# A change to a kernel

A Trainium2 kernel in raw Bass. Each change is traced through the code before it is run; then its result is given, and at the end why.

## The inputs

From the reference program:

~~~python
D_MODEL = 2048
BATCH = 1
SEQ = 256
DEPTH = 2
HEAD_DIM = 128
HEADS_PER_MIXER = D_MODEL // HEAD_DIM // 4
D_MIX = 4 * HEADS_PER_MIXER * HEAD_DIM
Q_BLOCK = 128
GRID_W = 64
NORM_EPS = 1e-6
ROPE_THETA = 10000.0
A_HEADS = HEADS_PER_MIXER
A_HALF = HEAD_DIM // 2
B_HEADS = HEADS_PER_MIXER
B_Q_RANK = 512
B_KV_RANK = 256
B_NOPE = 128
B_ROPE = 64
B_V = HEAD_DIM
C_HEADS = HEADS_PER_MIXER
C_KV_HEADS = C_HEADS // 2
D_HEADS = HEADS_PER_MIXER
D_PATTERNS = ((128, 1), (512, 4), (2048, 16))
D_PAD = max(w // 2 for w, _ in D_PATTERNS)
REL_BUCKETS = 32
REL_MAX_DIST = 1024
REL_HEADS = A_HEADS + D_HEADS
FFN_HIDDEN = -(-(8 * D_MODEL) // (3 * 256)) * 256
A_W = A_HEADS * HEAD_DIM
C_QW = C_HEADS * HEAD_DIM
C_KVW = C_KV_HEADS * HEAD_DIM
D_W = D_HEADS * HEAD_DIM
IN_SIZES = (A_W, A_W, A_W, B_Q_RANK, B_KV_RANK, B_ROPE, C_QW, C_KVW, C_KVW, D_W, D_W, D_W)
IN_COLS = sum(IN_SIZES)
SPLIT_POINTS = tuple(sum(IN_SIZES[:i + 1]) for i in range(len(IN_SIZES) - 1))
def setup_inputs(seed: int = 0) -> dict:
    key = jax.random.key(seed)
    ks = jax.random.split(key, 18)
    f32 = jnp.float32
    def nrm(k, shape, scale):
        return jax.random.normal(k, shape, f32) * scale
    def gain(k, shape):
        return 1.0 + 0.02 * jax.random.normal(k, shape, f32)
    return {
        'x': nrm(ks[0], (BATCH, SEQ, D_MODEL), 1.0),
        'rel_bias': nrm(ks[1], (REL_BUCKETS, REL_HEADS), 0.5),
        'norm_mix_pre': gain(ks[2], (DEPTH, D_MODEL)),
        'norm_mix_post': gain(ks[3], (DEPTH, D_MODEL)),
        'norm_ffn_pre': gain(ks[4], (DEPTH, D_MODEL)),
        'norm_ffn_post': gain(ks[5], (DEPTH, D_MODEL)),
        'w_in': nrm(ks[6], (DEPTH, D_MODEL, IN_COLS), D_MODEL ** -0.5),
        'diff_lambda': nrm(ks[7], (DEPTH, 4, A_HALF), 0.1),
        'diff_subln': gain(ks[8], (DEPTH, HEAD_DIM)),
        'mla_q_norm': gain(ks[9], (DEPTH, B_Q_RANK)),
        'mla_kv_norm': gain(ks[10], (DEPTH, B_KV_RANK)),
        'mla_w_uq': nrm(ks[11], (DEPTH, B_Q_RANK, B_HEADS * (B_NOPE + B_ROPE)), B_Q_RANK ** -0.5),
        'mla_w_ukv': nrm(ks[12], (DEPTH, B_KV_RANK, B_HEADS * (B_NOPE + B_V)), B_KV_RANK ** -0.5),
        'gqa_q_norm': gain(ks[13], (DEPTH, HEAD_DIM)),
        'gqa_k_norm': gain(ks[14], (DEPTH, HEAD_DIM)),
        'w_out': nrm(ks[15], (DEPTH, D_MIX, D_MODEL), D_MIX ** -0.5),
        'w_gate_up': nrm(ks[16], (DEPTH, D_MODEL, 2 * FFN_HIDDEN), D_MODEL ** -0.5),
        'w_down': nrm(ks[17], (DEPTH, FFN_HIDDEN, D_MODEL), FFN_HIDDEN ** -0.5),
    }
def setup_inputs(seed=0):
    import zlib
    import numpy as np
    out = dict(_drawn_inputs(seed))
    spreads = {}
    factors = {'norm_ffn_post': 3.565,
     'diff_subln': 8.936,
     'mla_q_norm': 8.0,
     'mla_kv_norm': 8.0,
     'gqa_q_norm': 8.0,
     'gqa_k_norm': 8.0}
    for name, (base, spread) in spreads.items():
        noise = np.random.default_rng([zlib.crc32(name.encode()), seed]).standard_normal(out[name].shape)
        drawn = base * np.exp(spread * noise) if base else spread * noise
        out[name] = jnp.asarray(drawn.astype(out[name].dtype))
    for name, factor in factors.items():
        out[name] = (out[name] * factor).astype(out[name].dtype)
    return out
~~~

## The kernel

This version passes the check below. Parts that the changes do not touch are left out, as marked.

~~~python
from contextlib import ExitStack
import numpy as np
import concourse.bass as bass
from concourse import mybir
from concourse.alu_op_type import AluOpType as ALU
F32 = mybir.dt.float32
F32R = mybir.dt.float32r
ACT = mybir.ActivationFunctionType
AX_X = mybir.AxisListType.X
P = 128
LAYERS, D, SEQ = 2, 2048, 256
TT = SEQ // P
# ... lines 13 to 15 left out
SLAB = 2048
CH = 512
# ... lines 18 to 21 left out
Q_RANK, KV_RANK, NOPE, ROPE = 512, 256, 128, 64
C_HEADS, C_KV = 4, 2
IN_ORDER = ((B_CQ, 512), (B_CKV, 320), (C_Q, 512), (C_K, 512),
            (A_Q, 512), (A_K, 512), (A_V, 512), (D_Q, 512), (D_K, 512), (D_V, 512))
MLA_SIZE = (2048, 1024, 1024, 1024)
GU_CHUNKS, DN_SLABS = 22, 44
FRONT = [("in", c, j, IN_ORDER[c][1]) for c in range(4) for j in range(4)]
# ... lines 29 to 34 left out
S_GU = len(FRONT)
S_DN = S_GU + 4 * GU_CHUNKS
SLABS = S_DN + DN_SLABS
SIZE = [MLA_SIZE[f[1]] if f[0] == "mla" else 4 * f[3] for f in FRONT]
ENDS = [("in", c) for c in range(4)] + [("mla", j) for j in range(4)] + [("in", c) for c in range(4, 10)]
ENDS += [("out", c) for c in range(4)]
C_GU = len(ENDS)
C_DN = C_GU + GU_CHUNKS
CHUNKS = C_DN + 4
ORDER = {e: n for n, e in enumerate(ENDS)}
def last_slab(chunk):
    return max(s for s, f in enumerate(FRONT) if f[:2] == chunk)
ENDED = {last_slab(e): e for e in ENDS}
G_MIX, G_FFN, G_CQ, G_CKV, G_SUB, LAM0, ONE_LAM0 = 0, 16, 32, 36, 38, 39, 40
N_COLS = 41
G_CQN, G_CKN = 41, 41 + P
N_SMALL = 41 + 2 * P
# ... lines 52 to 64 left out
def build(nc, x_d, w_in, w_mla, w_out, w_gu, w_dn, small_d, gqa_d, post_mix, post_ffn, lam_d, rel_d,
          onehot_d, lncount_d, ident_d, rope_d, axial_d, out_d):
    ctx = ExitStack()
    with ctx:
        def sb(name, shape, dt=F32):
            return ctx.enter_context(nc.sbuf_tensor(name, shape, dt))
        def sem(name):
            return ctx.enter_context(nc.semaphore(name))
        ps = ctx.enter_context(nc.psum_tensor("ps", [P, 8, CH], F32))
# ... lines 74 to 82 left out
        w_hi = sb("w_hi", [P, 2, SLAB], F32R)
        w_lo = sb("w_lo", [P, 2, SLAB], F32R)
        bias = sb("bias", [P, 8, SEQ + P])
        c_hi = sb("c_hi", [P, 6, SEQ], F32R)
        c_lo = sb("c_lo", [P, 6, SEQ], F32R)
# ... lines 88 to 98 left out
        ident = sb("ident", [P, P])
        rope = sb("rope", [P, TT, 2, 32])
        axial = sb("axial", [P, 2, TT, 2, 32])
        small_all = sb("small_all", [P, LAYERS, N_SMALL])
        small = sb("small", [P, N_SMALL])
        lam_in = work[:, 0:LAYERS * 256].rearrange("p (l f d) -> p l f d", l=LAYERS, f=4)
# ... lines 105 to 107 left out
        lam_all = sb("lam_all", [P, LAYERS])
        lam = sb("lam", [P, 1])
        gsub = sb("gsub", [P, 1])
# ... lines 111 to 137 left out
        oh_s = tmp[0:32, 0:512]
        rel_s = tmp[0:32, 512:520]
        lnc_s = tmp[0:8, 1024:1536]
# ... lines 141 to 143 left out
        kvb = y[:, :, 768:1792]
        loaded = [sem("loaded0"), sem("loaded1")]
        hi_done = sem("hi_done")
# ... lines 147 to 153 stand in the diff
        rel_mm, rel_sum, rel_out, rel_in = sem("rel_mm"), sem("rel_sum"), sem("rel_out"), sem("rel_in")
        y_g1, y_g0 = sem("y_g1"), sem("y_g0")
        set_up = sem("set_up")
        lam_v, lam_a = sem("lam_v"), sem("lam_a")
        params = sem("params")
        hx_tr, hx_hi, hx_lo = sem("hx_tr"), sem("hx_hi"), sem("hx_lo")
        xsq, rs_ok = sem("xsq"), sem("rs_ok")
        post_load = sem("post_load")
        y_sq, y_sum, rsy_ok = sem("y_sq"), sem("y_sum"), sem("rsy_ok")
        sq_b, sq_c, ss_b, ss_c = sem("sq_b"), sem("sq_c"), sem("ss_b"), sem("ss_c")
        brs_ok, kpe_ok, c_ok, bq_ok = sem("brs_ok"), sem("kpe_ok"), sem("c_ok"), sem("bq_ok")
        ct_tr, ct_hi, ct_lo = sem("ct_tr"), sem("ct_hi"), sem("ct_lo")
        t_done, t_out = sem("t_done"), sem("t_out")
        s_done, m_ok, e_done, p_ok = sem("s_done"), sem("m_ok"), sem("e_done"), sem("p_ok")
# ... lines 168 to 173 stand in the diff
        mix_hi, mix_lo = sem("mix_hi"), sem("mix_lo")
# ... lines 175 to 181 stand in the diff
        def qkv_of(g, h, t):
            if g == "B":
                q = qb[:, t, h * (NOPE + ROPE):h * (NOPE + ROPE) + NOPE]
# ... lines 185 to 188 left out
        def scale_of(g):
            return {"A": 64, "B": NOPE + ROPE, "C": P, "D": P}[g] ** -0.5
        def slab_view(buf, slot, kts, cols):
# ... lines 192 to 211 stand in the diff
            def s_slot(s):
                return s % 2 if isinstance(s, int) else s_par[0]
            s_par = [0]
            def stream(la, w, base, count, first, per_layer):
                with sp.Fori(0, count // 2) as i:
# ... lines 217 to 220 left out
            with sp.Fori(0, LAYERS) as la:
# ... lines 222 to 225 left out
                at = 0
# ... lines 227 to 233 left out
            for c in range(4):
                sp.wait_ge(x_ready, 4 + LAYERS * 8 - 4 + c + 1)
                sp.dma_start(out_d[:, :, c * CH:(c + 1) * CH].rearrange("t p n -> p t n"),
                             x[:, :, c * CH:(c + 1) * CH]).then_inc(stored, 16)
            sp.wait_ge(stored, 64)
        @block.gpsimd
        def _(pool):
# ... lines 241 to 243 left out
            def link(ins):
                own[0] += 1
                ins.then_inc(pool_own, 1)
                pool.wait_ge(pool_own, layer[0] * POOL_OWN + own[0])
            def rstd(out, mean, var, n):
                link(g.tensor_tensor(var, mean, eps_row[:, 0:n], ALU.add))
                return g.tensor_tensor(out, var, mhalf[:, 0:n], ALU.pow)
            for buf, value in ((mhalf[:], -0.5), (eps_row[:], EPS), (inv_head[:], 1.0 / P),
# ... lines 252 to 265 stand in the diff
            src = bass.AP(rel_rows.tensor, P - 1, [[REL - 1, P], [P * REL, 8], [1, SEQ + P]])
            g.dma_start(bias[:], src).then_inc(rel_in, 16)
# ... lines 268 to 277 stand in the diff
                tl = tmp[:].rearrange("p (t n) -> p t n", t=TT)
                pool.wait_ge(acc_free, la * CHUNKS + ORDER["in", 1] + 3)
                g.tensor_tensor(tl, lat, lat, ALU.mult).then_inc(sq_b, 1)
                pool.wait_ge(ss_b, la + 1)
                link(g.tensor_tensor(bmean[:], bss[:], inv_rank[:], ALU.mult))
# ... lines 283 to 299 left out
                g.sem_inc(kpe_ok, 1)
                pool.wait_ge(acc_free, la * CHUNKS + ORDER["mla", 1] + 3)
# ... lines 302 to 306 left out
                g.sem_inc(bq_ok, 1)
                cqk = qkv[:, :, C_Q:C_Q + 768]
                pool.wait_ge(acc_free, la * CHUNKS + ORDER["in", 3] + 3)
                link(g.tensor_tensor(tl, cqk, cqk, ALU.mult))
                g.sem_inc(sq_c, 1)
# ... lines 312 to 321 left out
                for t in range(TT):
                    pair = cqk[:, t, :].rearrange("p (h f w d) -> p h f w d", f=2, w=2, d=32)
# ... lines 324 to 326 left out
                g.sem_inc(c_ok, 1)
                pool.wait_ge(ao_ss, la + 1)
                link(g.tensor_tensor(amean[:], ass[:], inv_head[:, 0:8], ALU.mult))
                rstd(ars[:], amean[:], avar[:], 8).then_inc(ao_rs, 1)
                pool.wait_ge(y_sum, la * 2 + 1)
                g.tensor_tensor(rsy[:], ysum[:], mhalf[:, 0:TT], ALU.pow).then_inc(rsy_ok, 1)
                pool.wait_ge(xsq, la * 2 + 2)
# ... lines 334 to 339 stand in the diff
        def _(act):
            a = nc.scalar
            la_ = [0]
            def hi(s, size=SLAB):
                k, par = s
                act.wait_ge(loaded[par], (la_[0] * (SLABS // 2) + k) * 16 + 16)
                act.wait_ge(used, (la_[0] * (SLABS // 2) + k) * 2 + (par + 1))
                a.activation(w_hi[:, par, 0:size], raw[:, par, 0:size], ACT.Copy).then_inc(hi_done, 1)
# ... lines 348 to 353 stand in the diff
                        last = a.activation(h_hi[:, k, :], ps[:, 4 + b % 4, kk * SEQ:(kk + 1) * SEQ],
                                            ACT.Copy, scale=small[:, col + k:col + k + 1])
                    last.then_inc(hx_hi, 1)
                act.wait_ge(x_ready, la_[0] * 8 + (4 * n + 4))
                if n == 1:
                    act.dma_start(gpost, post_ffn[bass.ds(la_[0], 1), :].to_broadcast([P, D])).then_inc(post_load, 16)
                for t in range(TT):
# ... lines 361 to 368 stand in the diff
                        act.wait_ge(y_g1, before)
                    a.activation(tmp[:, t * CH:(t + 1) * CH], ps[:, banks + t, :], ACT.Square, scale=D ** -0.5,
                                 accum_out=yss[:, t, quarter]).then_inc(y_sq, 1)
            def front_hi(s):
                hi((s // 2, s % 2), SIZE[s] if s < S_GU else SLAB)
# ... lines 374 to 380 stand in the diff
                if chunk == ("mla", 0):
                    act.wait_ge(brs_ok, la + 1)
                act.wait_ge(used, la * SLABS + (last_slab(chunk) + 3))
                for t in range(TT):
                    if kind == "in":
                        at, n = IN_ORDER[c]
                        dst, scale = qkv[:, t, at:at + n], rs[:, t:t + 1]
                    else:
                        n = (512, 256, 512, 512)[c]
                        at = (0, 512, 0, 512)[c]
# ... lines 391 to 394 left out
            def attend(half, late):
                la = la_[0]
                if not late:
                    if half == 2 * S_OUT:
                        act.wait_ge(used, la * SLABS + (S_OUT + 2))
# ... lines 400 to 411 left out
                    if (i := unit(half, TURN)) is not None:
                        act.wait_ge(pt_done, la * NU + (i + 1))
                        a.activation(PT, ps[:, 6 + 1, :], ACT.Copy).then_inc(pt_out, 1)
                        if i == NU - 1:
                            act.dma_start(gpost, post_mix[bass.ds(la, 1), :].to_broadcast([P, D])).then_inc(post_load, 16)
# ... lines 417 to 425 left out
                if (i := unit(half, EXP)) is not None:
                    g, h = UNITS[i]
                    act.wait_ge(m_ok, la * NU + (i + 1))
                    for m in range(2 if g == "A" else 1):
                        for t in range(TT):
                            cols = slice(t * SEQ, (t + 1) * SEQ)
# ... lines 432 to 436 left out
                if (i := unit(half, OUT)) is not None:
                    g, h = UNITS[i]
                    act.wait_ge(o_done, la * NU + (i + 1))
                    o = ps[:, 7, 0:SEQ]
# ... lines 441 to 443 left out
                    else:
                        dst = qkv[:, :, A_Q + h * P:A_Q + (h + 1) * P] if g == "A" else heads_out[:, h]
# ... lines 446 to 465 stand in the diff
                    if s >= 1:
                        front_hi(s + 1)
# ... lines 468 to 476 left out
                def gu_chunk(n, par, turn):
# ... lines 478 to 490 left out
                    act.wait_ge(used, la * SLABS + n * 4 + (S_GU + 6))
# ... lines 492 to 497 left out
                def turned(n, par):
                    act.wait_ge(ht_tr, la * GU_CHUNKS + n + 1)
                    dst = big[:, bass.ds(n * 512, 512)]
                    a.activation(dst, ps[:, 4 + par, :], ACT.Copy).then_inc(ht_out, 1)
                def hid_hi(j, par):
                    src = big[:, bass.ds(j * 512, 512)]
                    a.activation(c_hi[:, 2 * par:2 * par + 2, :].rearrange("p k n -> p (k n)"), src,
                                 ACT.Copy).then_inc(hid_hi_ok, 1)
# ... lines 506 to 511 left out
                def dn(k, par):
                    act.wait_ge(used, (la * (SLABS // 2) + (S_DN // 2) + k) * 2 + (par + 1))
                act.wait_ge(ht_out, la * GU_CHUNKS + (GU_CHUNKS + 2))
                for half in range(2):
                    with act.Fori(0, 10) as i:
                        for par in range(2):
# ... lines 518 to 531 stand in the diff
            la_ = [0]
            def split_product(out, k, t, w, wl, first, last, hh=h_hi, hl=h_lo):
                cols = slice(t * P, (t + 1) * P)
                t_.matmul(out, hh[:, k, cols], w, start=first, stop=False)
                t_.matmul(out, hh[:, k, cols], wl, start=False, stop=False)
# ... lines 537 to 549 stand in the diff
                                                 slab_view(w_lo, j % 2, 4, CH)[:, kk, :],
                                                 kt == 0, kt == KT - 1)
                    last.then_inc(used, 1)
                    if j == 1 and middle:
# ... lines 554 to 563 stand in the diff
                        for t in range(TT):
                            k = 2 * b + kk
                            last = turn(ps[:, 4 + b % 4, kk * SEQ + t * P:kk * SEQ + (t + 1) * P],
                                        x[:, t, k * P:(k + 1) * P])
                    last.then_inc(hx_tr, 1)
# ... lines 569 to 579 stand in the diff
                        pe.wait_ge(t_out, la * NU + i)
                    if g == "D" and h >= 2:
                        pe.wait_ge(ao_lo, la * 2 + (h - 1))
                    if h == 0:
                        ready = {"B": ("mla", 3), "C": ("in", 3), "A": ("in", 5), "D": ("in", 8)}[g]
                        pe.wait_ge(acc_free, la * CHUNKS + (ORDER[ready] + 3))
# ... lines 586 to 590 left out
                    for t in range(TT):
# ... lines 592 to 594 left out
                        if g == "B":
                            at = h * (NOPE + ROPE) + NOPE
# ... lines 597 to 622 left out
                def outputs(i):
                    g, h = UNITS[i]
                    pe.wait_ge(pt_out, la * NU + i + 1)
                    if g in "AD" and h == 0:
                        pe.wait_ge(acc_free, la * CHUNKS + (ORDER["in", 6 if g == "A" else 9] + 3))
# ... lines 628 to 638 left out
                def steps(half):
# ... lines 640 to 654 left out
                    if half == LATENT_AT:
                        pe.wait_ge(acc_free, la * CHUNKS + (ORDER["in", 1] + 3))
                        for b in range(3):
                            for kk in range(2):
                                for t in range(TT):
                                    k = 2 * b + kk
                                    last = turn(ps[:, 4 + b, kk * SEQ + t * P:kk * SEQ + (t + 1) * P],
                                                qkv[:, t, B_CQ + k * P:B_CQ + (k + 1) * P])
                            last.then_inc(ct_tr, 1)
                for s, (kind, c, j, n) in enumerate(FRONT):
                    steps(2 * s)
# ... lines 666 to 673 stand in the diff
                        if j == 3:
                            pe.wait_ge(o_out, la * NU + NU)
# ... lines 676 to 679 left out
                    slab_ready(s // 2, s % 2)
                    kts = SIZE[s] // n
                    k0 = (0, 0, 4, 4)[c] if kind == "mla" else 4 * j
                    total = {"mla": kts}.get(kind, KT)
# ... lines 684 to 689 stand in the diff
                        for t in range(TT):
                            kt = kk if kind == "mla" else k0 + kk
                            last = split_product(ps[:, 2 * (order % 2) + t, 0:n], k0 + kk, t,
                                                 slab_view(w_hi, s % 2, kts, n)[:, kk, :],
# ... lines 694 to 700 stand in the diff
                    for kk in range(2):
                        for t in range(TT):
                            last = turn(ps[:, 4 + par, kk * SEQ + t * P:kk * SEQ + (t + 1) * P],
                                        act_tile[:, par, t, kk * P:(kk + 1) * P])
# ... lines 705 to 728 stand in the diff
                    if half == 1:
                        pe.wait_ge(ht_out, la * GU_CHUNKS + (GU_CHUNKS + 2))
                    dn_slab(k, 0, half, True, False)
                    if half == 0:
                        hid_turn(21, 1)
                    dn_slab(k, 1, half, False, False)
# ... lines 735 to 742 stand in the diff
            la_ = [0]
            own = [0]
            def link(ins):
                own[0] += 1
                ins.then_inc(dve_own, 1)
                dve.wait_ge(dve_own, la_[0] * DVE_OWN + own[0])
            def lo(s, size=SLAB):
                k, par = s
                dve.wait_ge(hi_done, (la_[0] * (SLABS // 2) + k) * 2 + (par + 1))
                v.tensor_tensor(w_lo[:, par, 0:size], raw[:, par, 0:size], w_hi[:, par, 0:size].bitcast(F32),
                                ALU.subtract).then_inc(lo_done, 1)
            def hx_b(n, b):
                col = G_MIX if n == 0 else G_FFN
                dve.wait_ge(hx_hi, (la_[0] * 2 + n) * 8 + (b + 1))
                for kk in range(2):
                    k = 2 * b + kk
                    last = v.scalar_tensor_tensor(h_lo[:, k, :], ps[:, 4 + b % 4, kk * SEQ:(kk + 1) * SEQ],
# ... lines 760 to 768 stand in the diff
                dve.wait_ge(y_g0, sq - 1)
                dve.wait_ge(y_sq, sq * 2)
                dve.sem_inc(acc_free, 1)
            def x_update(n):
                v.tensor_reduce(ysum[:], yss[:], AX_X, ALU.add).then_inc(y_sum, 1)
                dve.wait_ge(rsy_ok, la_[0] * 2 + n + 1)
                dve.wait_ge(acc_free, la_[0] * CHUNKS + (C_GU + 2 if n == 0 else CHUNKS + 2))
                if n == 1:
                    for c in range(4):
# ... lines 778 to 791 stand in the diff
                cols = slice(c * CH, (c + 1) * CH)
                for t in range(TT):
                    last = v.scalar_tensor_tensor(x[:, t, cols], y[:, t, cols], rsy[:, t:t + 1], x[:, t, cols],
                                                  ALU.mult, ALU.add)
                last.then_inc(x_ready, 1)
            def front_lo(s):
                lo((s // 2, s % 2), SIZE[s] if s < S_GU else SLAB)
# ... lines 799 to 809 stand in the diff
                                           lam_in[:, la, 2 * f + 1, :], ALU.mult)
            last.then_inc(lam_v, 1)
            dve.wait_ge(lam_v, 1)
# ... lines 813 to 826 stand in the diff
                def softmax_max(i):
                    g, h = UNITS[i]
                    b = i % 2
                    dve.wait_ge(s_done, la * NU + i + 1)
                    if g in "AD":
                        maps = 2 if g == "A" else 1
                        for m in range(maps):
                            for t in range(TT):
                                cols = slice(t * SEQ, (t + 1) * SEQ)
                                at = (1 - t) * P
# ... lines 837 to 843 left out
                    else:
                        link(v.tensor_reduce(mx[:, b, 0:2], ps[:, 5, :].rearrange("p (t n) -> p t n", t=TT),
                                             AX_X, ALU.max))
                        v.tensor_scalar(nmax[:, b, 0:2], mx[:, b, 0:2], -scale_of(g), None, ALU.mult).then_inc(m_ok, 1)
                def softmax_norm(i):
                    g, h = UNITS[i]
# ... lines 850 to 855 stand in the diff
                            cols = slice(t * SEQ, (t + 1) * SEQ)
                            last = v.tensor_scalar(prob[:, b, 1, cols], prob[:, b, 1, cols], rlam[:, b, t:t + 1],
                                                   None, ALU.mult)
                        link(last)
                    else:
                        link(v.reciprocal(rsum[:, b, 0:2], esum[:, b, 0:2]))
                    for t in range(TT):
                        cols = slice(t * SEQ, (t + 1) * SEQ)
# ... lines 864 to 871 left out
                def attend(half, late):
# ... lines 873 to 928 left out
                    if half in A_TURN:
                        n = A_TURN.index(half)
                        k = MIX_AT["A"] + 2 * n
                        dve.wait_ge(ao_hi, la * 2 + (n + 1))
                        v.scalar_tensor_tensor(h_lo[:, k:k + 2, :].rearrange("p k n -> p (k n)"), ps[:, 4, :], gsub[:],
# ... lines 934 to 940 stand in the diff
                    if s >= 1:
                        front_lo(s + 1)
# ... lines 943 to 949 left out
                def hid_lo(j, par, count):
                    dve.wait_ge(hid_hi_ok, count)
                    src = big[:, bass.ds(j * 512, 512)]
                    hh = c_hi[:, 2 * par:2 * par + 2, :].rearrange("p k n -> p (k n)").bitcast(F32)
                    v.tensor_tensor(c_lo[:, 2 * par:2 * par + 2, :].rearrange("p k n -> p (k n)"), src, hh,
                                    ALU.subtract).then_inc(hid_lo_ok, 1)
                base = la * 44
# ... lines 957 to 978 left out
                for half in range(2):
                    with dve.Fori(0, 10) as i:
# ... lines 981 to 992 stand in the diff
                    raise ValueError(f"DVE_OWN = {own[0]}")
def constants():
    rel = np.arange(511) - 255
    n = np.abs(rel)
    nf = np.maximum(n, 8).astype(np.float32)
    large = 8 + (np.log(nf / np.float32(8)) / np.float32(np.log(1024 / 8)) * np.float32(8)).astype(np.int32)
# ... lines 999 to 1011 left out
    rope = angles(pos, 64).reshape(2, TT, P, 32).transpose(2, 1, 0, 3)
    ax = np.stack([angles(pos // 64, 64), angles(pos % 64, 64)], 1)
    axial = ax.reshape(2, 2, TT, P, 32).transpose(3, 0, 2, 1, 4)
    return {"onehot_d": onehot, "lncount_d": lncount, "ident_d": np.eye(P, dtype=np.float32),
            "rope_d": np.ascontiguousarray(rope), "axial_d": np.ascontiguousarray(axial)}
def lay_out(v):
    L = LAYERS
# ... lines 1019 to 1022 left out
    slabs = lambda m, c: m.reshape(L, 4, 4, P, c, CH).transpose(0, 4, 1, 3, 2, 5).reshape(L, c, 4, P, SLAB)
# ... lines 1024 to 1028 left out
    w_out = v["w_out"].reshape(L, 4, 512, D)[:, [1, 2, 0, 3]].reshape(L, D, D)
    w_out = slabs(w_out, 4).reshape(L, 16, P, SLAB)
    w_out = w_out[:, [4 * c + j for kind, c, j, _ in FRONT if kind == "out"]].reshape(L * 16, P, SLAB)
    gu = v["w_gate_up"].reshape(L, 4, 4, P, 2, GU_CHUNKS, 256).transpose(0, 5, 1, 3, 2, 4, 6)
    dn = v["w_down"].reshape(L, 22, 2, P, 2, 1024).transpose(0, 4, 1, 3, 2, 5)
    uq = v["mla_w_uq"].reshape(L, 4, P, 768).transpose(0, 2, 1, 3)
# ... lines 1035 to 1051 stand in the diff
def kernel(**inputs):
    import concourse.bacc as bacc
    from concourse.bass_utils import run_bass_kernel_spmd
    nc = bacc.Bacc("TRN2", target_bir_lowering=False, num_devices=1)
    arrays = lay_out({n: np.asarray(m) for n, m in inputs.items()})
    args = {n: nc.dram_tensor(n, m.shape, mybir.dt.from_np(m.dtype), kind="ExternalInput").ap()
# ... lines 1058 to 1062 left out
~~~

## The check

Each version is built for the chip and then run in the instruction-level simulator with its race detector on. The run must end, and the outputs must be finite and agree with the reference within bounds. A version can fail by a data race, a semaphore race, a deadlock, NaN or inf, wrong values, a read of memory that it has not written, or a refusal by the build. The simulator fills memory that was never written with NaN and refuses most reads of bytes that still belong to an earlier tile.

## Change 1, to the kernel above

~~~diff
--- before.py
+++ after.py
@@ -147,7 +147,8 @@
         lo_done = sem("lo_done")
         used = sem("used")
         acc_free = sem("acc_free")
-        x_load = sem("x_load")
+        x_load = [sem(f"x_load{c}") for c in range(4)]
+        i_load, s_load, l_load = sem("i_load"), sem("s_load"), sem("l_load")
         x_ready = sem("x_ready")
         c_load = sem("c_load")
         r_load = sem("r_load")
@@ -168,6 +169,7 @@
         pt_done, pt_out = sem("pt_done"), sem("pt_out")
         o_done, o_hi, o_out = sem("o_done"), sem("o_hi"), sem("o_out")
         ao_ss, ao_rs, ao_n, ao_tr, ao_hi, ao_lo = (sem(n) for n in ("ao_ss", "ao_rs", "ao_n", "ao_tr", "ao_hi", "ao_lo"))
+        dn_first = sem("dn_first")
         sw_g = sem("sw_g")
         ht_tr = sem("ht_tr")
         ht_out = sem("ht_out")
@@ -175,7 +177,7 @@
         hid_hi_ok, hid_lo_ok = sem("hid_hi_ok"), sem("hid_lo_ok")
         dve_own, pool_own = sem("dve_own"), sem("pool_own")
         stored = sem("stored")
-        DVE_OWN, POOL_OWN = 41, 27
+        DVE_OWN, POOL_OWN = 41, 26
         block = ctx.enter_context(nc.Block())
         def heads_hi_lo(k):
             return (c_hi, c_lo) if k < EARLY else (h_hi, h_lo)
@@ -192,20 +194,10 @@
             return buf[:, slot, 0:kts * cols].rearrange("p (k n) -> p k n", k=kts)
         @block.sync
         def _(sp):
-            sp.dma_start(oh_s, onehot_d).then_inc(r_load, 16)
-            sp.dma_start(rel_s, rel_d).then_inc(r_load, 16)
-            sp.dma_start(lnc_s, lncount_d).then_inc(r_load, 16)
-            for t in range(TT):
-                sp.dma_start(x[:, t, :], x_d[t]).then_inc(x_load, 16)
-            sp.dma_start(ident[:], ident_d).then_inc(c_load, 16)
-            sp.dma_start(rope[:], rope_d).then_inc(c_load, 16)
-            sp.dma_start(axial[:], axial_d).then_inc(c_load, 16)
-            sp.dma_start(small_all[:, :, 0:N_COLS], small_d).then_inc(c_load, 16)
-            for la in range(LAYERS):
-                sp.dma_start(small_all[:, la, G_CQN:N_SMALL],
-                             gqa_d[la:la + 1, :].to_broadcast([P, 2 * P])).then_inc(c_load, 16)
-            sp.dma_start(lam_in[:].rearrange("p l f d -> p (l f d)"),
-                         lam_d.to_broadcast([P, LAYERS * 256])).then_inc(c_load, 16)
+            sp.dma_start(x[:, :, 0:CH], x_d[:, :, 0:CH].rearrange("t p n -> p t n")).then_inc(x_load[0], 16)
+            sp.dma_start(small_all[:, :, 0:N_COLS], small_d).then_inc(s_load, 16)
+            sp.dma_start(small_all[:, :, G_CQN:N_SMALL],
+                         gqa_d.to_broadcast([P, LAYERS, 2 * P])).then_inc(s_load, 16)
             def load(la, s, src, size=SLAB):
                 sp.wait_ge(lo_done, la * SLABS + s + 1)
                 sp.dma_start(raw[:, s_slot(s), 0:size], src).then_inc(loaded[s_slot(s)], 16)
@@ -252,14 +244,26 @@
                                (inv_rank[:, 0:2], 1.0 / Q_RANK), (yss[:, :, 4:5], EPS), (inv_rank[:, 2:4], 1.0 / KV_RANK)):
                 g.memset(buf, value).then_inc(set_up, 1)
             pool.wait_ge(set_up, 6)
-            pool.wait_ge(c_load, 7 * 16)
+            def set_params(at):
+                g.tensor_copy(small[:], small_all[:, at, :].rearrange("p a n -> p (a n)")).then_inc(params, 1)
+            def set_lambda(at):
+                g.tensor_copy(lam[:], lam_all[:, at]).then_inc(params, 1)
+                g.tensor_tensor(gsub[:], small[:, G_SUB:G_SUB + 1], small[:, ONE_LAM0:ONE_LAM0 + 1], ALU.mult).then_inc(params, 1)
+            pool.wait_ge(s_load, 32)
+            set_params(slice(LAYERS - 1, LAYERS))
+            for c in range(4):
+                pool.wait_ge(x_load[c], 16)
+                pool.sem_inc(x_ready, 1)
             pool.wait_ge(lam_a, 1)
             g.tensor_tensor(lam_d1[:], lam_e[:, :, 0], lam_e[:, :, 1], ALU.subtract).then_inc(set_up, 1)
             pool.wait_ge(set_up, 7)
             g.tensor_tensor(lam_all[:], lam_d1[:], small_all[:, :, LAM0], ALU.add).then_inc(set_up, 1)
             pool.wait_ge(set_up, 8)
+            pool.wait_ge(params, 1)
+            set_lambda(slice(LAYERS - 1, LAYERS))
             pool.wait_ge(rel_sum, 1)
             pool.wait_ge(loaded[1], 16)
+            pool.wait_ge(x_ready, 4)
             g.dma_start(rel_rows.rearrange("h (q r) -> h q r", r=REL),
                         relrow_s[:, 0:REL].unsqueeze(1).to_broadcast([8, P, REL])).then_inc(rel_out, 16)
             pool.wait_ge(rel_out, 16)
@@ -268,10 +272,6 @@
             with pool.Fori(0, LAYERS) as la:
                 layer[0] = la
                 own[0] = 0
-                pool.wait_ge(x_ready, la * 8 + 4)
-                g.tensor_copy(small[:], small_all[:, bass.ds(la, 1), :].rearrange("p a n -> p (a n)")).then_inc(params, 1)
-                link(g.tensor_copy(lam[:], lam_all[:, bass.ds(la, 1)]))
-                g.tensor_tensor(gsub[:], small[:, G_SUB:G_SUB + 1], small[:, ONE_LAM0:ONE_LAM0 + 1], ALU.mult).then_inc(params, 1)
                 pool.wait_ge(xsq, la * 2 + 1)
                 rstd(rs[:], xss[:], xvar[:], TT).then_inc(rs_ok, 1)
                 lat = qkv[:, :, B_CQ:B_CQ + 768]
@@ -334,6 +334,10 @@
                 rstd(rs[:], xss[:], xvar[:], TT).then_inc(rs_ok, 1)
                 pool.wait_ge(y_sum, la * 2 + 2)
                 g.tensor_tensor(rsy[:], ysum[:], mhalf[:, 0:TT], ALU.pow).then_inc(rsy_ok, 1)
+                pool.wait_ge(x_ready, la * 8 + 12)
+                set_params(bass.ds(la, 1))
+                pool.wait_ge(params, la * 3 + 4)
+                set_lambda(bass.ds(la, 1))
                 if own[0] != POOL_OWN:
                     raise ValueError(f"POOL_OWN = {own[0]}")
         @block.scalar
@@ -348,6 +352,8 @@
             def hx(n):
                 col = G_MIX if n == 0 else G_FFN
                 for b in range(8):
+                    if n == 0 and b == 2:
+                        hi((0, 1))
                     act.wait_ge(hx_tr, (la_[0] * 2 + n) * 8 + b + 1)
                     for kk in range(2):
                         k = 2 * b + kk
@@ -361,8 +367,8 @@
                     last = a.activation(y[:, t, :], x[:, t, :], ACT.Square, scale=D ** -0.5,
                                         accum_out=xss[:, t:t + 1])
                 last.then_inc(xsq, 1)
-            def y_squares(slabs, banks, quarter, before):
-                act.wait_ge(used, slabs)
+            def y_squares(end, banks, quarter, before):
+                act.wait_ge(*end)
                 act.wait_ge(y_sq, before * 2)
                 for t in range(TT):
                     if t == 1:
@@ -374,7 +380,7 @@
             def take(chunk):
                 la, (kind, c), bank = la_[0], chunk, 2 * (ORDER[chunk] % 2)
                 if kind == "out":
-                    y_squares(la * SLABS + (last_slab(chunk) + 3), bank, slice(c, c + 1), la * 8 + (c + 1))
+                    y_squares((used, la * SLABS + (last_slab(chunk) + 3)), bank, slice(c, c + 1), la * 8 + (c + 1))
                     return
                 if chunk == ("in", 0):
                     act.wait_ge(rs_ok, la * 2 + 1)
@@ -446,20 +452,30 @@
                         a.activation(dst, o.rearrange("p (t d) -> p t d", t=TT), ACT.Copy).then_inc(o_out, 1)
                 if half in A_TURN:
                     b = A_TURN.index(half)
-                    act.wait_ge(params, la * 2 + 2)
+                    act.wait_ge(params, la * 3 + 3)
                     act.wait_ge(ao_tr, la * 2 + (b + 1))
                     k = MIX_AT["A"] + 2 * b
                     a.activation(h_hi[:, k:k + 2, :].rearrange("p k n -> p (k n)"), ps[:, 4, :],
                                  ACT.Copy, scale=gsub[:]).then_inc(ao_hi, 1)
+            act.dma_start(ident[:], ident_d).then_inc(i_load, 16)
+            act.dma_start(lam_in[:].rearrange("p l f d -> p (l f d)"),
+                          lam_d.to_broadcast([P, LAYERS * 256])).then_inc(l_load, 16)
+            act.dma_start(oh_s, onehot_d).then_inc(r_load, 16)
+            act.dma_start(rel_s, rel_d).then_inc(r_load, 16)
+            act.dma_start(lnc_s, lncount_d).then_inc(r_load, 16)
             act.wait_ge(lam_v, 2)
             a.activation(lam_e[:].rearrange("p l f -> p (l f)"), lam_e[:].rearrange("p l f -> p (l f)"),
                          ACT.Exp).then_inc(lam_a, 1)
+            act.wait_ge(loaded[0], 16)
+            for c in range(1, 4):
+                act.dma_start(x[:, :, c * CH:(c + 1) * CH],
+                              x_d[:, :, c * CH:(c + 1) * CH].rearrange("t p n -> p t n")).then_inc(x_load[c], 16)
+            act.dma_start(rope[:], rope_d).then_inc(c_load, 16)
+            act.dma_start(axial[:], axial_d).then_inc(c_load, 16)
             with act.Fori(0, LAYERS) as la:
                 la_[0] = la
                 hi((0, 0))
-                hi((0, 1))
-                act.wait_ge(params, la * 2 + 1)
-                act.wait_ge(x_load, 32)
+                act.wait_ge(params, la * 3 + 1)
                 hx(0)
                 for s in range(S_GU):
                     attend(2 * s, False)
@@ -518,14 +534,13 @@
                             dn(i + (1 + 11 * half), par)
                             hid_hi(i * 2 + (2 + par), par)
                             hi((i + (S_DN // 2 + 1 + 11 * half), par))
-                    if half == 0:
-                        for par in range(2):
-                            dn(11, par)
-                            hid_hi(par, par)
-                            hi((S_DN // 2 + 11, par))
                     for q in range(2):
-                        y_squares(la * SLABS + (S_DN + 22 * half + 24), 4 * half + 2 * q, slice(2 * half + q, 2 * half + q + 1),
-                                  la * 8 + (5 + 2 * half + q))
+                        if half == 0:
+                            dn(11, q)
+                            hid_hi(q, q)
+                            hi((S_DN // 2 + 11, q))
+                        y_squares((dn_first, la * 2 + (half + 1)) if q == 0 else (used, la * SLABS + (S_DN + 22 * half + 24)),
+                                  4 * half + 2 * q, slice(2 * half + q, 2 * half + q + 1), la * 8 + (5 + 2 * half + q))
         @block.tensor
         def _(pe):
             t_ = nc.tensor
@@ -537,13 +552,16 @@
                 return t_.matmul(out, hl[:, k, cols], w, start=False, stop=last)
             def slab_ready(k, par):
                 pe.wait_ge(lo_done, (la_[0] * (SLABS // 2) + k) * 2 + (par + 3))
-            def chunk(k, c, par, middle=None, h_base=None):
+            def chunk(k, c, par, middle=None, first=False):
                 pe.wait_ge(acc_free, c + 1)
                 for j in range(4):
-                    pe.wait_ge(hx_lo, h_base + (2 * j + 2))
                     slab_ready(k + j // 2, j % 2)
                     for kk in range(4):
                         kt = 4 * j + kk
+                        if first and j == 0 and kk >= 1:
+                            hx(1, kk)
+                        if first and kk % 2 == 0:
+                            pe.wait_ge(hx_lo, la_[0] * 16 + (8 + 2 * j + kk // 2 + 1))
                         for t in range(TT):
                             last = split_product(ps[:, 2 * par + t, :], kt, t,
                                                  slab_view(w_hi, j % 2, 4, CH)[:, kk, :],
@@ -554,10 +572,9 @@
                         middle()
             def turn(out, src):
                 return t_.transpose(out, src, ident[:])
-            def hx(n):
-                for b in range(8):
-                    if b % 2 == 0:
-                        pe.wait_ge(x_ready, la_[0] * 8 + (4 * n + b // 2 + 1))
+            def hx(n, pair):
+                pe.wait_ge(x_ready, la_[0] * 8 + (4 * n + pair + 1))
+                for b in (2 * pair, 2 * pair + 1):
                     if b >= 4:
                         pe.wait_ge(hx_lo, (la_[0] * 2 + n) * 8 + b - 3)
                     for kk in range(2):
@@ -569,11 +586,10 @@
             pe.wait_ge(r_load, 48)
             t_.matmul(ps[0:8, 0, :], rel_s, oh_s, start=True, stop=True).then_inc(rel_mm, 1)
             pe.wait_ge(rel_sum, 1)
-            pe.wait_ge(c_load, 7 * 16)
-            pe.wait_ge(x_load, 32)
+            pe.wait_ge(i_load, 16)
             with pe.Fori(0, LAYERS) as la:
                 la_[0] = la
-                hx(0)
+                hx(0, 0)
                 def transposes(i):
                     g, h = UNITS[i]
                     if i >= 1:
@@ -666,8 +682,6 @@
                     order = ORDER[kind, c]
                     if j == 0:
                         pe.wait_ge(acc_free, la * CHUNKS + (order + 1))
-                    if (kind, c) == ("in", 0):
-                        pe.wait_ge(hx_lo, la * 16 + (2 * j + 2))
                     if kind == "mla":
                         pe.wait_ge(ct_lo, la * 3 + 3)
                     if kind == "out" and c < 2:
@@ -684,6 +698,10 @@
                     for kk in range(kts):
                         if kk == kts // 2:
                             steps(2 * s + 1)
+                        if s == 0 and kk >= 1:
+                            hx(0, kk)
+                        if (kind, c) == ("in", 0) and kk % 2 == 0:
+                            pe.wait_ge(hx_lo, la * 16 + (2 * j + kk // 2 + 1))
                         hh, hl = {"mla": (c_hi, c_lo), "out": heads_hi_lo(k0 + kk), "in": (h_hi, h_lo)}[kind]
                         if (kind, c, j, kk) == ("out", 0, 1, EARLY - 4):
                             pe.wait_ge(mix_lo, la + 1)
@@ -694,7 +712,7 @@
                                                  slab_view(w_lo, s % 2, kts, n)[:, kk, :],
                                                  kt == 0, kt == total - 1, hh, hl)
                     last.then_inc(used, 1)
-                hx(1)
+                hx(1, 0)
                 def hid_turn(n, par):
                     pe.wait_ge(acc_free, la * CHUNKS + n + (C_GU + 3))
                     pe.wait_ge(ht_out, la * GU_CHUNKS + n + 1)
@@ -705,24 +723,27 @@
                     last.then_inc(ht_tr, 1)
                 def gu_chunk(n, par, turned):
                     middle = (lambda: hid_turn(n - 1, 1 - par)) if turned else None
-                    chunk(n * 2 + S_GU // 2, la * CHUNKS + n + C_GU, par, middle, h_base=la * 16 + 8)
+                    chunk(n * 2 + S_GU // 2, la * CHUNKS + n + C_GU, par, middle, first=isinstance(n, int) and n == 0)
                 gu_chunk(0, 0, False)
                 with pe.Fori(0, 10) as i:
                     gu_chunk(i * 2 + 1, 1, True)
                     gu_chunk(i * 2 + 2, 0, True)
                 gu_chunk(21, 1, True)
+                def dn_quarter(par, half, q, first, last):
+                    for kk in range(2):
+                        for t in range(TT):
+                            w = slab_view(w_hi, par, 2, 1024)[:, kk, q * CH:(q + 1) * CH]
+                            wl = slab_view(w_lo, par, 2, 1024)[:, kk, q * CH:(q + 1) * CH]
+                            mm = split_product(ps[:, 4 * half + 2 * q + t, :], 2 * par + kk, t, w, wl,
+                                               first and kk == 0, last and kk == 1, c_hi, c_lo)
+                    return mm
                 def dn_slab(k, par, half, first, last):
                     slab_ready(k, par)
                     pe.wait_ge(hid_lo_ok, la * DN_SLABS + (k - S_DN // 2) * 2 + (par + 1))
                     for q in range(2):
                         if first and half == 0:
                             pe.wait_ge(acc_free, la * CHUNKS + (C_DN + 1 + q))
-                        for kk in range(2):
-                            for t in range(TT):
-                                w = slab_view(w_hi, par, 2, 1024)[:, kk, q * CH:(q + 1) * CH]
-                                wl = slab_view(w_lo, par, 2, 1024)[:, kk, q * CH:(q + 1) * CH]
-                                mm = split_product(ps[:, 4 * half + 2 * q + t, :], 2 * par + kk, t, w, wl,
-                                                   first and kk == 0, last and kk == 1, c_hi, c_lo)
+                        mm = dn_quarter(par, half, q, first, last)
                     mm.then_inc(used, 1)
                 for half in range(2):
                     k = S_DN // 2 + 11 * half
@@ -735,8 +756,16 @@
                     with pe.Fori(0, 9) as i:
                         for par in range(2):
                             dn_slab(i + (k + 1), par, half, False, False)
-                    dn_slab(k + 10, 0, half, False, False)
-                    dn_slab(k + 10, 1, half, False, True)
+                    for par in range(2):
+                        slab_ready(k + 10, par)
+                        pe.wait_ge(hid_lo_ok, la * DN_SLABS + (k + 10 - S_DN // 2) * 2 + (par + 1))
+                    for q in range(2):
+                        for par in range(2):
+                            mm = dn_quarter(par, half, q, False, par == 1)
+                            if q == 1:
+                                mm.then_inc(used, 1)
+                        if q == 0:
+                            mm.then_inc(dn_first, 1)
         @block.vector
         def _(dve):
             v = nc.vector
@@ -760,9 +789,9 @@
                                                   small[:, col + k:col + k + 1], h_hi[:, k, :].bitcast(F32),
                                                   ALU.mult, ALU.subtract)
                 last.then_inc(hx_lo, 1)
-            def y_gain(slabs, sq, bank, cols, n):
+            def y_gain(end, sq, bank, cols, n):
                 dve.wait_ge(post_load, la_[0] * 32 + (16 + 16 * n))
-                dve.wait_ge(used, slabs)
+                dve.wait_ge(*end)
                 v.tensor_tensor(y[:, 1, cols], ps[:, bank + 1, :], gpost[:, cols], ALU.mult).then_inc(y_g1, 1)
                 dve.wait_ge(y_sq, sq * 2 - 1)
                 v.tensor_tensor(y[:, 0, cols], ps[:, bank, :], gpost[:, cols], ALU.mult).then_inc(y_g0, 1)
@@ -778,14 +807,13 @@
                         quarter(c)
                     return
                 quarter(0)
-                quarter(1)
                 hx_b(1, 0)
                 hx_b(1, 1)
-                front_lo(S_GU + 1)
-                quarter(2)
+                for c in range(1, 4):
+                    quarter(c)
                 hx_b(1, 2)
                 hx_b(1, 3)
-                quarter(3)
+                front_lo(S_GU + 1)
                 for b in range(4, 8):
                     hx_b(1, b)
             def quarter(c):
@@ -799,11 +827,9 @@
             dve.sem_inc(lo_done, 2)
             dve.sem_inc(used, 2)
             dve.sem_inc(acc_free, 2)
-            dve.sem_inc(x_ready, 4)
             dve.sem_inc(ht_out, 2)
             dve.sem_inc(y_sq, 2)
-            dve.wait_ge(c_load, 7 * 16)
-            dve.wait_ge(set_up, 6)
+            dve.wait_ge(l_load, 16)
             for la in range(LAYERS):
                 for f in range(2):
                     last = v.tensor_tensor(lam_prod[:, 2 * la + f, :], lam_in[:, la, 2 * f, :],
@@ -813,14 +839,13 @@
             v.tensor_reduce(lam_e[:].rearrange("p l f -> p (l f)"), lam_prod[:], AX_X, ALU.add).then_inc(lam_v, 1)
             dve.wait_ge(rel_mm, 1)
             v.tensor_tensor(relrow_s, ps[0:8, 0, :], lnc_s, ALU.add).then_inc(rel_sum, 1)
-            dve.wait_ge(x_load, 32)
             with dve.Fori(0, LAYERS) as la:
                 la_[0] = la
                 own[0] = 0
-                dve.wait_ge(params, la * 2 + 1)
+                dve.wait_ge(params, la * 3 + 1)
                 for b in range(8):
                     hx_b(0, b)
-                    if b == 1:
+                    if b == 0:
                         lo((0, 0))
                     if b == 3:
                         lo((0, 1))
@@ -850,6 +875,8 @@
                     b = i % 2
                     dve.wait_ge(e_done, la * NU + i + 1)
                     if g == "A":
+                        if h == 0:
+                            dve.wait_ge(params, la * 3 + 2)
                         link(v.reciprocal(rsum[:, b, :], esum[:, b, :]))
                         link(v.tensor_scalar(rlam[:, b, :], rsum[:, b, 2:4], lam[:], None, ALU.mult))
                         for t in range(TT):
@@ -934,7 +961,7 @@
                                                h_hi[:, k:k + 2, :].rearrange("p k n -> p (k n)").bitcast(F32),
                                                ALU.mult, ALU.subtract).then_inc(ao_lo, 1)
                 def out_gain(c):
-                    y_gain(la * SLABS + (last_slab(("out", c)) + 3), la * 8 + (c + 2), 2 * (ORDER["out", c] % 2), slice(c * CH, (c + 1) * CH), 0)
+                    y_gain((used, la * SLABS + (last_slab(("out", c)) + 3)), la * 8 + (c + 2), 2 * (ORDER["out", c] % 2), slice(c * CH, (c + 1) * CH), 0)
                 dve.wait_ge(rel_in, 16)
                 for s in range(S_GU):
                     attend(2 * s, False)
@@ -981,12 +1008,12 @@
                         for par in range(2):
                             hid_lo(i * 2 + (2 + par), par, base + i * 2 + (22 * half + 3 + par))
                             lo((i + (S_DN // 2 + 1 + 11 * half), par))
-                    if half == 0:
-                        for par in range(2):
-                            hid_lo(par, par, base + 22 + par + 1)
-                            lo((S_DN // 2 + 11, par))
                     for q in range(2):
-                        y_gain(la * SLABS + (S_DN + 22 * half + 24), la * 8 + (4 + 2 * half + q + 2), 4 * half + 2 * q,
+                        if half == 0:
+                            hid_lo(q, q, base + 22 + q + 1)
+                            lo((S_DN // 2 + 11, q))
+                        y_gain((dn_first, la * 2 + (half + 1)) if q == 0 else (used, la * SLABS + (S_DN + 22 * half + 24)),
+                               la * 8 + (4 + 2 * half + q + 2), 4 * half + 2 * q,
                                slice((2 * half + q) * CH, (2 * half + q + 1) * CH), 1)
                 x_update(1)
                 if own[0] != DVE_OWN:
@@ -1035,17 +1062,18 @@
     ukv = v["mla_w_ukv"].reshape(L, 2, P, 1024).transpose(0, 2, 1, 3)
     mla = np.concatenate([m.reshape(L, P, -1) for m in (uq[..., :512], uq[..., 512:], ukv[..., :512], ukv[..., 512:])], 2)
     col = lambda m: m.reshape(L, -1, P).transpose(2, 0, 1)
+    next_first = [(n + 1) % L for n in range(L)]
     lam0 = [0.8 - 0.6 * np.exp(-0.3 * n) for n in range(L)]
     const = np.broadcast_to(np.array([[a, 1.0 - a] for a in lam0], np.float32), (P, L, 2))
     small = np.concatenate([col(v[n]) for n in ("norm_mix_pre", "norm_ffn_pre", "mla_q_norm", "mla_kv_norm", "diff_subln")]
-                           + [const], 2)
+                           + [const], 2)[:, next_first]
     arrays = {
         "x_d": v["x"].reshape(TT, P, D), "w_in": w_in, "w_mla": mla,
         "w_out": w_out, "w_gu": gu.reshape(L * GU_CHUNKS * 4, P, SLAB),
         "w_dn": dn.reshape(L * DN_SLABS, P, SLAB), "small_d": small,
-        "gqa_d": np.concatenate([v["gqa_q_norm"], v["gqa_k_norm"]], 1),
+        "gqa_d": np.concatenate([v["gqa_q_norm"], v["gqa_k_norm"]], 1)[None, next_first],
         "post_mix": v["norm_mix_post"], "post_ffn": v["norm_ffn_post"],
-        "lam_d": v["diff_lambda"].reshape(1, -1), "rel_d": v["rel_bias"],
+        "lam_d": v["diff_lambda"][next_first].reshape(1, -1), "rel_d": v["rel_bias"],
     }
     arrays.update(constants())
     return {n: asc(m) for n, m in arrays.items()}
~~~

### Trace

1. Hunks in order.
 - Semaphores: `x_load` becomes four, and `i_load`, `s_load`, `l_load`, `dn_first` are new. `POOL_OWN` goes from 27 to 26.
 - SP loads x quarter 0 and `small_all`. Three `c_load`/`r_load` groups leave SP.
 - Pool prologue: loses `pool.wait_ge(c_load, 7 * 16)` and gains `set_params`, the `x_ready` increments and `set_lambda`. The loop head moves to the loop end.
 - ACT: `hi((0, 1))` moves inside `hx(0)`. ACT issues ident, lam, rel tables, x quarters 1 to 3, rope and axial. Params thresholds and the y_squares tail change.
 - PE: `hx(n, pair)` is interleaved with the first slab, and the DN tail is split by quarter.
 - DVE: `y_gain` and x_update order change, and prologue waits go.
 - Host: layer order is rotated in small, gqa and lam.

2. Rotation. `next_first = [1, 0]`, so `small_all[:, 1]` holds layer 0. The prologue copies `slice(LAYERS - 1, LAYERS)`, slot 1, which is layer 0. The end of trip 0 copies `bass.ds(0, 1)`, which is layer 1. `lam_all` follows because lam_d, LAM0 and ONE_LAM0 rotate alike. `gqa_d` is [1, 2, 256], broadcast to [P, 2, 256] and matching `small_all[:, :, G_CQN:N_SMALL]`. Values are right.

3. Params counts. The prologue gives 1, 2, 3 (small, lam, gsub). Trip 0's end gives 4, 5, 6. ACT and DVE wait `la * 3 + 1` (1, 4), the lam reader waits `la * 3 + 2` (2, 5), and gsub waits `la * 3 + 3` (3, 6). Can the new small overwrite one still in use? Pool waits `x_ready, la * 8 + 12`, which the last quarter of `x_update(1)` gives, after every hx and attend read. The gsub multiply waits `params, la * 3 + 4`. Closed. One `link` left the loop, so 27 becomes 26.

4. x_ready. Pool adds 1 after each `x_load[c]`, giving 4; DVE adds 8 a layer. PE waits `la*8 + 4n + pair + 1`: 1..4, then 5..8, then 9..12. ACT's full square waits 4. The x quarters are waited for before any read.

5. First slab on PE. `hx(0, 0)` does b=0,1 in banks 4,5. `slab_ready(0, 0)` needs lo_done 3: DVE runs `lo((0, 0))` after b=0, and ACT ran `hi((0, 0))` first. At kk=0 PE waits hx_lo 1. At kk=1 b=2,3 are transposed. At kk=2 `hx(0, 2)` sends b=4 after hx_lo 1, b=5 after 2, then waits hx_lo 2. At kk=3 b=6,7 need 3 and 4. None needs the slab's own end, so no cycle. ACT's `hi((0, 1))` at b=2 needs used 2, already seeded. The accumulators are banks 0,1 and the transposes banks 4 to 7, so zero regions are separate.

6. First gate/up chunk. DVE does quarter 0, hx_b 0 and 1, quarters 1 to 3, hx_b 2 and 3, then `front_lo(S_GU + 1)`. PE needs hx_lo +9 at kk=0 and transposes the pairs meanwhile; b=7 needs only b=3's lo. PE needs slab S_GU+1 at j=1, after all transposes are issued. ACT's call for that slab is in left-out lines, but either place around `hx(1)` leaves ACT able to finish.

7. DN tail. PE waits both slabs and both hid_lo first. Do those need used from slab S_DN+20? ACT's last loop trip, i=9, half 0, waits used S_DN+20+par+1 (seed 2), so slabs up to S_DN+18+par; no. Then q=0 over both par gives dn_first 1 (half 1: 2), matching `la * 2 + (half + 1)`. q=1 gives used twice. ACT's q=0 read uses banks 0,1 while PE writes 2,3; half 1 uses 4,5 against 6,7. DVE's `y_gain` q=0 needs only y_sq and dn_first. ACT's `dn(11, 1)` needs used S_DN+24, which the second q=1 increment supplies. Closed without collision or cycle.

8. Removed waits and their buffers.
 - ident: PE waits `i_load, 16`.
 - lam_in: DVE waits `l_load, 16`.
 - rel tables: PE waits `r_load, 48`, DVE follows through rel_mm.
 - small_all: Pool waits `s_load, 32`, the total of two DMAs.
 - set_up 6 on DVE: Pool passed it before its params increment, which DVE awaits.
 - relrow_s: params 1 now precedes its DMA, where the old loop-head increment followed `rel_out`. Its placement is left out, so no claim.

9. rope and axial: who waits for them now? The writes are `act.dma_start(rope[:], rope_d).then_inc(c_load, 16)` and the same for axial, a total of 32. All three printed waits on c_load, in Pool, PE and DVE, were `7 * 16` and all are deleted. No added line names c_load in a wait. A left-out line would be unchanged and would have been redundant beside the old prologue waits.

10. Who reads the tables? The rotation work belongs to Pool: the stretch ending in `g.sem_inc(kpe_ok, 1)`, the bq stretch, and `pair = cqk[:, t, :].rearrange("p (h f w d) -> p h f w d", f=2, w=2, d=32)` before c_ok. Their operand lines are left out, but the table shapes with last dim 32 fit those views and Pool held a c_load wait. Does another semaphore order them? Pool's path to kpe_ok passes, among others, waits on x_load, params, rel_out, xsq, acc_free and ss_b. ACT issues the rope DMA before its loop, so its issue precedes xsq, but issue is not completion. The Trainium skill's DMA page says a transfer's data is known landed once its full semaphore count arrives, and that sharing an issuing queue orders nothing.

11. Weighing. Steps 2 to 7 close. The open place is layer 0's first rotation read against the rope DMA write, then axial in the C norm. With long timing slack the bytes have probably landed, so values would look right, but nothing orders the two accesses on any schedule. A hidden c_load wait is the main doubt. The forecast is a data race reported on rope, between the ACT-queue DMA and the Pool read.

Verdict before the run: it fails with a data race (chance of passing: 13 in 100).

### Result

The version failed with a data race.

~~~text
RaceCondition: Single-core race (core 0)
READ(rope) without proper synchronization with prior op WRITE(rope) that updates c_load to 16, but this READ only waited on c_load >= 0. The prior op is SDMA packets on HWDGE queue of Activation (qActDynamicHW) engines 0,1,2,3,4,5,6,7,8,9,10,11,12,13,14,15 (#8 on engine 0).
Prior Instruction I-620 : ACT DMACopy out=[dt.float32@rope_set:[[128, 128], [1, 128]]] in=[dt.float32@rope_d_set:[[128, 128], [1, 128]]] queue=qActDynamicHW mode=Copy oob_is_err=True cce_op=AluOpType.bypass single_packet=False ant_dge_precooked=True  update:S[c_load]+=16
Current Instruction I-449 :  PL TensorTensor out=[dt.float32@tmp_set:[[1536, 128], [1, 64]]] in=[dt.float32@big_set+2304:[[11264, 128], [5120, 2], [1, 32]], dt.float32@rope_set:[[128, 128], [64, 2], [1, 32]]] op=AluOpType.mult 
~~~

## Trying a fix

Steps 9 and 10 found this fault: the Pool TensorTensor I-449 reads rope having waited on c_load >= 0, against ACT's DMACopy I-620. One Pool wait for 32, both table DMAs, placed before the loop also covers axial, the same slip.

~~~diff
--- before.py
+++ after.py
@@ -268,4 +268,5 @@
                         relrow_s[:, 0:REL].unsqueeze(1).to_broadcast([8, P, REL])).then_inc(rel_out, 16)
             pool.wait_ge(rel_out, 16)
+            pool.wait_ge(c_load, 32)
             src = bass.AP(rel_rows.tensor, P - 1, [[REL - 1, P], [P * REL, 8], [1, SEQ + P]])
             g.dma_start(bias[:], src).then_inc(rel_in, 16)
~~~

Only the rope and axial DMAs are printed as raising c_load, 16 each, so 32 means both tables have landed, and the count never falls. Pool already waits for x_load[1..3], which ACT issues just before them, so no cycle arises. It is no link, so POOL_OWN stays 26. The remaining risk is a second race later on, around the moved params updates or the new down-projection tail; their printed orderings close. Chance of passing: 85 in 100.

The patched version passed the check.

The run shows that waiting for both table loads removes the reported race, and it shows no second fault. The message names `rope` alone, and no run waited for one table without the other, so that `axial` needs the wait too is inferred from the code. The patched version was not run on a chip. The patch cures the fault: the total of both loads is awaited before any Pool read in the loop. It also holds back more than the rotation reads: the bias load, which the wait precedes, and Pool's first `rstd` of layer 0 now come after both table loads. A wait beside `pool.wait_ge(ss_b, la + 1)` would leave these two free, but was not run.

## Why change 1 failed

The deciding rule is on the Trainium skill's DMA page: a transfer's data is known to have landed once its full completion count arrives, and an earlier DMA's completion on the same queue says nothing about a later one's. Before the change, Pool's prologue wait `pool.wait_ge(c_load, 7 * 16)` covered its rotation reads.

By that page a chip has the same missing order and could read stale table bytes. This was not run on a chip.

The trace in hindsight. Steps 9 and 10 decided it: a total of 32 on `c_load`, no wait left, and Pool as the reader. Step 10's clause that a shared issuing queue orders nothing is too wide: within one ring a later packet's write comes after an earlier packet's read, though a read or a write after an earlier write is not ordered. That order does not help Pool's read. Step 7 has a false clause, "needs only y_sq and dn_first": `y_gain` also waits `post_load` at `la_[0] * 32 + (16 + 16 * n)` and `y_g0` at `sq - 1`, and in half 0 DVE first runs `hid_lo(0, 0, ...)` and a `lo`. The clause in step 7 does not touch the fault. Step 10 rested on left-out rotation lines, inferred from shapes; the message confirms `rope` with Pool. Step 11's doubt about a hidden `c_load` wait is settled by the message. The message does not name `axial`. Step 6's place of ACT's slab call and step 8's `relrow_s` lines stay unprinted, though the patched version passes with them unchanged.

To carry over. When a change moves DMAs, splits their shared semaphore or deletes a wait on it, list each loaded buffer. For every engine that reads it, find what orders the read after the load: here, a wait for the full count of the semaphore that the load now increments, either on that engine or on another engine behind which a semaphore orders the read.
